# A change to a kernel

A Trainium2 kernel in raw Bass. Each change is traced through the code before it is run; then its result is given, and at the end why.

## The inputs

From the reference program:

~~~python
D_MODEL = 1024
BATCH = 1
SEQ = 2048
DEPTH = 1
GRID_W = 64
CTX_LEN = 256
RET_HEAD_DIM = 128
RET_WIDTH = D_MODEL // 2
RET_HEADS = RET_WIDTH // RET_HEAD_DIM
RET_CHUNK = 128
RET_EPS = 1e-5
ROPE_BASE = 10000.0
RWKV_HEAD_DIM = 64
RWKV_WIDTH = D_MODEL // 2
RWKV_HEADS = RWKV_WIDTH // RWKV_HEAD_DIM
DECAY_LORA = 64
ICLR_LORA = 64
GATE_LORA = 128
RWKV_EPS = 64e-5
N_EXPERTS = 16
EXPERT_FF = 1024
CAPACITY_FACTOR = 2
N_MOD = 6
NORM_EPS = 1e-6
STATE_SIZES = (RET_WIDTH, RET_WIDTH, RWKV_WIDTH, RWKV_WIDTH, DECAY_LORA, ICLR_LORA)
QUERY_SIZES = (RET_WIDTH, RET_WIDTH, RWKV_WIDTH, GATE_LORA, 2 * D_MODEL)
STATE_COLS = sum(STATE_SIZES)
IN_COLS = STATE_COLS + sum(QUERY_SIZES)
SHIFT_STATE_COLS = 2 * RWKV_WIDTH + DECAY_LORA + ICLR_LORA
SHIFT_QUERY_COLS = RWKV_WIDTH + GATE_LORA
SHIFT_COLS = SHIFT_STATE_COLS + SHIFT_QUERY_COLS
kernel_name = 'hybrid_retention_rwkv7_ecmoe_dit_layer'
_drawn_inputs = setup_inputs
def setup_inputs(seed: int = 0) -> dict:
    key = jax.random.key(seed)
    ks = iter(jax.random.split(key, 32))
    f32 = jnp.float32
    def nrm(shape, scale):
        return scale * jax.random.normal(next(ks), shape, f32)
    L, D = DEPTH, D_MODEL
    ret_init = jnp.log(-jnp.log1p(-(2.0 ** (-5.0 - jnp.arange(RET_HEADS, dtype=f32)))))
    return {
        'x': nrm((BATCH, SEQ, D), 1.0),
        'c': nrm((BATCH, D), 1.0),
        'ctx': nrm((BATCH, CTX_LEN, D), 1.0),
        'c_ctx': nrm((D,), 1.0),
        'w_mod': nrm((L, D, N_MOD * D), 0.5 * D ** -0.5),
        'b_mod': nrm((L, N_MOD * D), 0.02),
        'norm_g': 1.0 + nrm((L, 4, D), 0.05),
        'w_in': nrm((L, D, IN_COLS), D ** -0.5),
        'ret_log_decay': ret_init[None, None, :] + nrm((L, 2, RET_HEADS), 0.1),
        'ret_gn_g': 1.0 + nrm((L, RET_WIDTH), 0.05),
        'rwkv_mu': jax.random.uniform(next(ks), (L, 2, SHIFT_COLS), f32, 0.0, 0.5),
        'rwkv_k_k': 0.85 + nrm((L, RWKV_WIDTH), 0.05),
        'rwkv_k_a': 1.0 + nrm((L, RWKV_WIDTH), 0.05),
        'rwkv_r_k': nrm((L, RWKV_WIDTH), 0.1),
        'rwkv_w0': jax.random.uniform(next(ks), (L, 2, RWKV_WIDTH), f32, -6.0, 0.0),
        'rwkv_w2': nrm((L, 2, DECAY_LORA, RWKV_WIDTH), 0.5 * DECAY_LORA ** -0.5),
        'rwkv_a0': nrm((L, 2, RWKV_WIDTH), 0.1),
        'rwkv_a2': nrm((L, 2, ICLR_LORA, RWKV_WIDTH), ICLR_LORA ** -0.5),
        'rwkv_g2': nrm((L, GATE_LORA, RWKV_WIDTH), GATE_LORA ** -0.5),
        'rwkv_ln_g': 1.0 + nrm((L, RWKV_WIDTH), 0.05),
        'rwkv_ln_b': nrm((L, RWKV_WIDTH), 0.02),
        'w_br_ret': nrm((L, RET_WIDTH, D), RET_WIDTH ** -0.5),
        'w_br_rwkv': nrm((L, RWKV_WIDTH, D), RWKV_WIDTH ** -0.5),
        'w_out': nrm((L, D, D), D ** -0.5),
        'w_router': nrm((L, D, N_EXPERTS), D ** -0.5),
        'w_gate': nrm((L, N_EXPERTS, D, EXPERT_FF), D ** -0.5),
        'w_up': nrm((L, N_EXPERTS, D, EXPERT_FF), D ** -0.5),
        'w_down': nrm((L, N_EXPERTS, EXPERT_FF, D), EXPERT_FF ** -0.5),
    }
def setup_inputs(seed=0):
    import zlib
    import numpy as np
    out = dict(_drawn_inputs(seed))
    spreads = {}
    factors = {'rwkv_ln_b': 7.867, 'rwkv_a0': 3.592, 'rwkv_w2': 2.667}
    for name, (base, spread) in spreads.items():
        noise = np.random.default_rng([zlib.crc32(name.encode()), seed]).standard_normal(out[name].shape)
        drawn = base * np.exp(spread * noise) if base else spread * noise
        out[name] = jnp.asarray(drawn.astype(out[name].dtype))
    for name, factor in factors.items():
        out[name] = (out[name] * factor).astype(out[name].dtype)
    return out
~~~

## The kernel

This version passes the check below. Parts that the changes do not touch are left out, as marked.

~~~python
from contextlib import ExitStack
import numpy as np
import concourse.bass as bass
from concourse import mybir
F32 = mybir.dt.float32
F32R = mybir.dt.float32r
BF16 = mybir.dt.bfloat16
I32 = mybir.dt.int32
U32 = mybir.dt.uint32
ALU = mybir.AluOpType
ACT = mybir.ActivationFunctionType
AX = mybir.AxisListType
P = 128
D = 1024
KT = D // P
CTX, LAT = 256, 2048
# ... lines 17 to 19 left out
RH, RD = 4, 128
WH, WD = 8, 64
HALF = 512
NE, CAP, FF = 16, 256, 1024
# ... lines 24 to 27 left out
ds = bass.ds
Z_RK, Z_RV, Z_K, Z_V, Z_WA, Z_GD, Z_RQ, Z_R, Z_RG, Z_MG = 0, 4, 8, 12, 16, 17, 18, 22, 26, 30
NZ = 46
START = 1
class Room:
# ... lines 33 to 38 left out
        done = self.stack.__exit__(*a)
# ... lines 40 to 43 left out
    def sb(self, name, shape, dt=F32):
        return self.stack.enter_context(self.nc.sbuf_tensor(f"{self.tag}__{name}", list(shape), dt))
    def ps(self, name, shape, dt=F32):
        return self.stack.enter_context(self.nc.psum_tensor(f"{self.tag}__{name}", list(shape), dt))
    def sem(self, name, start=None):
        self.sems.append((self.nc.alloc_semaphore(f"{self.tag}__{name}"), self.start if start is None else start))
        return self.sems[-1][0]
    def block(self):
        for sem, start in self.sems:
# ... lines 53 to 57 left out
class Steps:
    def __init__(self, eng, sem, base=0):
        self.eng, self.sem, self.base, self.n = eng, sem, base, 0
    def done(self, ins):
        self.n += 1
        return ins.then_inc(self.sem, 1)
    def wait(self):
        self.eng.wait_ge(self.sem, self.base + self.n + START)
# ... lines 66 to 70 left out
def modulation(nc, T):
    NB, W = MOD // 512, 512
# ... lines 73 to 124 left out
        ident = room.sb("ident", [P, P])
# ... lines 126 to 139 left out
            const_in, ready = r1.sem("const_in"), r1.sem("ready")
# ... lines 141 to 299 left out
def rwkv_channels(nc, T):
    W = TOK + 1
    SEGS = [(0, CTX, 0), (CTX + 1, W, CTX)]
    with Room(nc, "rch", start=0) as room:
        sb, sem = room.sb, room.sem
        ones = sb("ones", [P, P])
# ... lines 306 to 310 left out
        X = [sb(f"X{u}", [P, W + 2]) for u in range(3)]
# ... lines 312 to 319 left out
        const_in, zeroed, keep_ok = sem("const_in"), sem("zeroed"), sem("keep_ok")
        x_in = [sem(f"x_in{u}") for u in range(3)]
        scaled, half, shifted = sem("scaled"), sem("half"), sem("shifted")
        squared, summed, rooted, ks_ok, kka_ok, recip, kkn_ok = [sem(n) for n in (
            "squared", "summed", "rooted", "ks_ok", "kka_ok", "recip", "kkn_ok")]
# ... lines 325 to 486 left out
def rwkv_chunks(nc, T):
# ... lines 488 to 490 left out
    with Room(nc, "rwc") as room:
        sb, sem = room.sb, room.sem
        ident = sb("ident", [P, P])
# ... lines 494 to 506 left out
        sg, L, D, D2, e_bk, e_rho, e_al, av, kd, bb, bon = [sb(n, [P, 4, C]) for n in (
            "sg", "L", "D", "D2", "e_bk", "e_rho", "e_al", "av", "kd", "bb", "bon")]
# ... lines 509 to 515 left out
        H = [sb(f"H{d}", [P, 4, WD]) for d in range(2)]
# ... lines 517 to 521 left out
        XB, TP, TTP = [[room.ps(f"{n}{g}", [P, 512]) for g in range(NG)] for n in ("XB", "TP", "TTP")]
# ... lines 523 to 525 left out
        const_in, const_ok, spent = sem("const_in"), sem("const_ok"), sem("spent")
# ... lines 527 to 532 left out
        S = {n: sem(n) for n in N}
# ... lines 534 to 642 left out
        def _(act):
# ... lines 644 to 674 left out
            def starts(d, at, ahead):
# ... lines 676 to 678 left out
                def turned(j):
# ... lines 680 to 752 left out
        def _(ve):
# ... lines 754 to 824 left out
            def body(i, d, at):
                e = 1 - d
                def state():
# ... lines 828 to 830 left out
                    for o in range(2):
                        r = slice(64 * o, 64 * o + 64)
                        ins = tt(H[e][r, :, :], TP[0][r, 0:256].rearrange("p (q c) -> p q c", q=4), hb[r, :, o, :], ALU.add)
# ... lines 834 to 869 left out
        def _(pe):
# ... lines 871 to 885 left out
            def pairs(q, d, at, ahead):
# ... lines 887 to 925 left out
            def inverse_seed(at):
                pe.wait_ge(S["hadd"], at("hadd") + START)
                pe.wait_ge(S["t32"], at("t32") + START)
                for g in range(NG):
# ... lines 930 to 933 left out
                    mm(TTP[g][:, :], identb[:, :], TTb[:, g, :, :].rearrange("p h c -> p (h c)"), start=True, stop=False,
                       skip_group_check=True).then_inc(S["t0m"], 1)
# ... lines 936 to 952 left out
            def right_side(e, at):
# ... lines 954 to 956 left out
                for q in range(4):
                    mm(f4(PB[0])[:, q, :], AR[e][:, q, 0, :], Hb[e][:, q, :, :].rearrange("p o c -> p (o c)"), start=(q == 0), stop=False,
                       skip_group_check=True)
                for n in range(WH):
                    m = mm(PB[0][:, WD * n:WD * n + WD], BK[e][:, n, 2, :], v_t[e][:, WD * n:WD * n + WD], start=False, stop=True,
                           skip_group_check=True)
# ... lines 963 to 981 left out
            def outputs1(e, at):
                pe.wait_ge(S["rhc"], at("rhc", 1) + START)
                for q in range(4):
                    mm(f4(PB[0])[:, q, :], Hb[e][:, q, :, :].rearrange("p o c -> p (o c)"), AR[e][:, q, 1, :], start=(q == 0), stop=False,
                       skip_group_check=True)
                for n in range(WH):
                    r = slice(64 * (n % 2), 64 * (n % 2) + 64)
                    m = mm(f4(PB[0])[r, n // 2, :], v_t[e][:, WD * n:WD * n + WD], BK[e][:, n, 3, :], start=False, stop=False,
                           skip_group_check=True)
# ... lines 991 to 996 left out
            def outputs2(e, at):
                pe.wait_ge(S["uc"], at("uc", 1) + START)
                for n in range(WH):
                    r = slice(64 * (n % 2), 64 * (n % 2) + 64)
                    m = mm(f4(PB[0])[r, n // 2, :], U[:, WD * n:WD * n + WD], BK[e][:, n, 1, :], start=False, stop=True,
                           skip_group_check=True)
                m.then_inc(S["ym"], 1)
            def state(e, at):
                pe.wait_ge(S["t32"], at("t32", 1) + START)
                for key, val in ((kappa_t, v_t[e]), (beta_t, U)):
                    for n in range(WH):
                        r, c = slice(64 * (n % 2), 64 * (n % 2) + 64), slice(WD * (n // 2), WD * (n // 2) + WD)
                        at_n = slice(WD * n, WD * n + WD)
                        m = mm(TP[0][r, c], key[e][:, at_n], val[:, at_n], start=(key is kappa_t and n < 2), stop=key is beta_t,
                               skip_group_check=True)
# ... lines 1012 to 1049 left out
def rotate(nc, T):
    with Room(nc, "rot") as room:
        sb, sem = room.sb, room.sem
# ... lines 1053 to 1057 left out
        const_in, fa, fb, fo, zero = sem("const_in"), sem("fa"), sem("fb"), sem("fo"), sem("zero")
# ... lines 1059 to 1076 left out
        def _(ve):
            ve.wait_ge(const_in, 32 + START)
            for j, (name, row, q, s, lo) in enumerate(JOBS):
                x1, x2 = x[j % 2]
# ... lines 1081 to 1092 left out
        def _(act):
            for j, (name, row, q, s, lo) in enumerate(JOBS):
# ... lines 1095 to 1097 left out
                for h in range(2):
                    if name == "kTr":
                        ins = act.activation(o[j % 2][h][:, 0:CTX], x[j % 2][h][:, 0:CTX], ACT.Copy, scale=s)
                    else:
                        ins = act.activation(o[j % 2][h][:, 0:CTX], cos[:, 0:CTX], ACT.Copy, scale=0.0)
# ... lines 1103 to 1119 left out
def retention_backward(nc, T):
    C = P
    with Room(nc, "rtb") as room:
        sb, sem = room.sb, room.sem
        ident = sb("ident", [P, P])
# ... lines 1125 to 1128 left out
        spent, const_in, setup, zeroed = sem("spent"), sem("const_in"), sem("setup"), sem("zeroed")
# ... lines 1130 to 1208 left out
def retention_forward(nc, T):
    C = P
    with Room(nc, "rtf") as room:
        sb, sem = room.sb, room.sem
        ident = sb("ident", [P, P])
# ... lines 1214 to 1222 left out
        kp, vp, s_p, o_p, rp, tp = [room.ps(n, [P, RH, C]) for n in ("kp", "vp", "s_p", "o_p", "rp", "tp")]
        spent, stats, const_in, setup, table, ready = sem("spent"), sem("stats"), sem("const_in"), sem("setup"), sem("table"), sem("ready")
# ... lines 1225 to 1316 left out
        def _(ve):
# ... lines 1318 to 1328 left out
            def body(u, f, s):
# ... lines 1330 to 1358 left out
                for h in range(RH):
                    ins = ve.tensor_scalar(on[:, h, :], o_p[:, h, :], mv[:, h, 0:1], rs[:, h:h + 1], ALU.subtract, ALU.mult)
                ins.then_inc(on_ok, 1)
            def gate(u, f):
                ve.wait_ge(o_turned, f + 1 + START)
                ve.wait_ge(y_out[u], (f - u) * 8 + START)
                for h in range(RH):
                    ins = ve.scalar_tensor_tensor(yr[u][:, h, :], tp[:, h, :], gn[:, h:h + 1], gT[u][:, h, :], ALU.mult, ALU.mult)
# ... lines 1367 to 1414 left out
def rwkv_output(nc, T):
    NL, B = LAT // P, 4
    with Room(nc, "rwo") as room:
        sb, sem = room.sb, room.sem
        ident, ln, eps = sb("ident", [P, P]), sb("ln", [P, 2, 4]), sb("eps", [P, 1])
# ... lines 1420 to 1432 left out
         wg_ok, w_ok) = [sem(n) for n in ("const_in", "spent", "be_ok", "ys_ok", "bn", "stats", "aggr", "rooted", "rec",
                                          "yc_ok", "yn_ok", "y_turned", "b_turned", "wn_ok", "wb_ok", "wg_ok", "w_ok")]
# ... lines 1435 to 1508 left out
        def _(act):
            act.wait_ge(const_in, 48 + START)
            with act.Fori(0, NL // B) as i:
                for u in range(B):
# ... lines 1513 to 1518 left out
                    for q in range(4):
                        ins = act.activation(wn[:, q, :], yp[u % 2][:, q, :], ACT.Identity, scale=ln[:, 0, q:q + 1], bias=ln[:, 1, q:q + 1])
# ... lines 1521 to 1542 left out
def branch_products(nc, T):
    W, NB, NM = 512, LAT // 512, KT
    with Room(nc, "brp") as room:
        sb, sem = room.sb, room.sem
# ... lines 1547 to 1621 left out
        def _(ve):
# ... lines 1623 to 1629 left out
            def gates(n, i):
# ... lines 1631 to 1669 left out
def mixer_output(nc, T):
    NL = LAT // P
    with Room(nc, "mxo") as room:
        sb, sem = room.sb, room.sem
# ... lines 1674 to 1676 left out
        m, x, yg, x1, xh = [[sb(f"{n}{u}", [P, KT, P] if n == "m" else [P, D]) for u in range(2)] for n in ("m", "x", "yg", "x1", "xh")]
# ... lines 1678 to 1682 left out
        (const_in, gg_ok, w_hi, w_lo, m_hi, m_lo, made, sums, rooted, rec, sums2, rooted2, rec2, yg_ok, x1_ok, xh_ok, spent) = [sem(n) for n in (
            "const_in", "gg_ok", "w_hi", "w_lo", "m_hi", "m_lo", "made", "sums", "rooted", "rec", "sums2", "rooted2", "rec2", "yg_ok",
            "x1_ok", "xh_ok", "spent")]
# ... lines 1686 to 1728 left out
        def pairs(eng, body):
# ... lines 1730 to 1813 left out
def router(nc, T):
    NL = LAT // P
    with Room(nc, "rou") as room:
        sb, sem = room.sb, room.sem
        ident, wr = sb("ident", [P, P]), sb("wr", [P, KT, NE])
# ... lines 1819 to 1821 left out
        affT = sb("affT", [NE, LAT])
        tp = [room.ps(f"tp{u}", [P, KT, P]) for u in range(2)]
        lg, ap = [[room.ps(f"{n}{u}", s) for u in range(2)] for n, s in (("lg", [P, NE]), ("ap", [NE, P]))]
        x_in = [sem(f"x_in{u}") for u in range(2)]
        (const_in, spent, turned, h_ok, h_rest, made, mx_ok, ex_ok, den_ok, af_ok, a_turned, a_ok, out) = [sem(n) for n in (
            "const_in", "spent", "turned", "h_ok", "h_rest", "made", "mx_ok", "ex_ok", "den_ok", "af_ok", "a_turned", "a_ok", "out")]
        block = room.block()
        @block.sync
        def _(sp):
            sp.dma_start(ident[:, :], T["ident"]).then_inc(const_in, 16)
            sp.dma_start(wr[:, :, :], T["w_router"][0].rearrange("(k p) e -> p k e", p=P)).then_inc(const_in, 16)
            for u in range(2):
                sp.dma_start(x[u][:, :], T["xh"][u * P:(u + 1) * P, :]).then_inc(x_in[u], 16)
            with sp.Fori(0, NL // 2 - 1) as i:
                for u in range(2):
                    at = sp.snap(i * (2 * P) + (2 + u) * P)
                    sp.wait_ge(turned, sp.snap(i * 2 + (u + 1) + START))
                    sp.sem_inc(spent, 1)
                    sp.dma_start(x[u][:, :], T["xh"][ds(at, P), :]).then_inc(x_in[u], 16)
            sp.wait_ge(a_ok, NL + START)
            sp.dma_start(T["affT"], affT[:, :]).then_inc(out, 16)
            sp.wait_ge(out, 16 + START)
        def ahead(eng, move, soft):
            move(0, 0)
            with eng.Fori(0, NL // 2 - 1) as i:
# ... lines 1847 to 1853 left out
        def _(pe):
            pe.wait_ge(const_in, 16 * 2 + START)
            def turn(u, n):
                pe.wait_ge(x_in[u], (n - u) * 8 + 16 + START)
                if not isinstance(n, int):
                    for moved in (h_ok, h_rest):
                        pe.wait_ge(moved, n - 1 + START)
                for k in range(KT):
                    t = pe.transpose(tp[u][:, k, :], x[u][:, k * P:(k + 1) * P], ident[:, :])
                t.then_inc(turned, 1)
# ... lines 1864 to 1872 left out
            def back(u, i, n):
                pe.wait_ge(af_ok, n + 1 + START)
                pe.wait_ge(a_ok, i * 2 + START)
                pe.transpose(ap[u][:, :], af[u][:, :], ident[:, :]).then_inc(a_turned, 1)
            with pe.Fori(0, NL // 2 - 1) as i:
# ... lines 1878 to 1886 left out
        def _(act):
            def move(u, n):
                act.wait_ge(turned, n + 1 + START)
                act.wait_ge(made, max(n - 1, 0) + START if isinstance(n, int) else n - 1 + START)
                act.activation(h[u][:, 0:KT // 2, :], tp[u][:, 0:KT // 2, :], ACT.Copy).then_inc(h_ok, 1)
            def soft(u, n):
                act.wait_ge(mx_ok, n + 1 + START)
                act.wait_ge(af_ok, n + START)
                act.activation(ex[u][:, :], lg[u][:, :], ACT.Exp, bias=mx[:, :], accum_out=den[:, :]).then_inc(ex_ok, 1)
                act.wait_ge(a_turned, n + 1 + START)
                act.activation(affT[:, ds(n * P, P)], ap[u][:, :], ACT.Copy).then_inc(a_ok, 1)
            ahead(act, move, soft)
        @block.vector
        def _(ve):
            def move(u, n):
                ve.wait_ge(turned, n + 1 + START)
                ve.wait_ge(made, max(n - 1, 0) + START if isinstance(n, int) else n - 1 + START)
                ve.tensor_copy(h[u][:, KT // 2:KT, :], tp[u][:, KT // 2:KT, :]).then_inc(h_rest, 1)
            def soft(u, n):
                ve.wait_ge(made, n + 1 + START)
                ve.wait_ge(ex_ok, n + START)
                ve.tensor_reduce(mx[:, :], lg[u][:, :], AX.X, ALU.max, negate=True).then_inc(mx_ok, 1)
                ve.wait_ge(ex_ok, n + 1 + START)
                ve.reciprocal(rden[:, :], den[:, :]).then_inc(den_ok, 1)
                ve.wait_ge(den_ok, n + 1 + START)
                ve.wait_ge(a_turned, max(n - 1, 0) + START if isinstance(n, int) else n - u + START)
                ve.tensor_scalar(af[u][:, :], ex[u][:, :], rden[:, 0:1], None, ALU.mult).then_inc(af_ok, 1)
# ... lines 1914 to 2064 stand in the diff
    ZEROED = 8 * (LAT // P)
    with Room(nc, "exp") as room:
        sb, sem = room.sb, room.sem
        ident, zero = sb("ident", [P, P]), sb("zero", [P, D])
        slots, gates = sb("slots", [P, NE, 2], I32), sb("gates", [P, NE, 2])
        raw = [sb(f"raw{s}", [P, KT, W]) for s in range(2)]
        wh, wl = [[sb(f"{n}{s}", [P, KT, W], F32R) for s in range(2)] for n in ("wh", "wl")]
        xg = [sb(f"xg{t}", [P, D]) for t in range(2)]
        xh, xl = sb("xh", [P, KT, CAP], F32R), sb("xl", [P, KT, CAP], F32R)
        sg, hv = sb("sg", [P, 2, W]), sb("hv", [P, 2, W])
        hh, hl = sb("hh", [P, 8, CAP], F32R), sb("hl", [P, 8, CAP], F32R)
        rows = [[sb(f"rows{u}{t}", [P, D]) for t in range(2)] for u in range(2)]
        offs = [[sb(f"offs{u}{t}", [P, 1], I32) for t in range(2)] for u in range(2)]
        gsc = [sb(f"gsc{u}", [P, 2]) for u in range(2)]
        acc = [room.ps(f"acc{a}", [P, 2, W]) for a in range(3)]
        tp = room.ps("tp", [P, KT, P])
        w_in = [sem(f"w_in{s}") for s in range(2)]
        x_in, added = [[sem(f"{n}{s}", start=0) for s in range(2)] for n in ("x_in", "added")]
        (const_in, zero_ok, w_hi, w_lo, made, turned, x_hi, x_lo, silu_ok, hid_ok, h_turned, h_hi, h_lo, rows_ok,
         lists_ok, spent, spent_v) = [sem(n) for n in ("const_in", "zero_ok", "w_hi", "w_lo", "made", "turned",
                                              "x_hi", "x_lo", "silu_ok", "hid_ok", "h_turned", "h_hi", "h_lo", "rows_ok", "lists_ok", "spent", "spent_v")]
        wx = T["w_x"]
        moe = T["moe"]
        hid_t = tp[:, :, :].rearrange("p (m t) c -> p m (t c)", t=2)
        block = room.block()
        def experts_of(eng, body):
            with eng.Fori(0, NE // 2) as i:
                for u in range(2):
                    body(u, i, i * 2 + u)
# ... lines 2094 to 2101 stand in the diff
                for s in range(2):
                    chunk = sp.snap((i * 2 + (2 + s)) % ALL)
                    sp.wait_ge(w_lo, sp.snap(i * 2 + (s + 1) + START))
                    sp.sem_inc(spent, 1)
                    sp.dma_start(raw[s][:, :, :], wx[ds(chunk, 1)]).then_inc(w_in[s], 16)
            for s in range(2):
                sp.wait_ge(w_in[s], 16 * (ALL // 2 + 1) + START)
        @block.gpsimd
        def _(gp):
            gp.memset(zero[:, :], 0.0).then_inc(zero_ok, 1)
            gp.wait_ge(zero_ok, 1 + START)
            def gather(u):
                for t in range(2):
                    gp.indirect_dma_start(xg[t][:, :], None, T["xh"], bass.IndirectOffsetOnAxis(offs[u][t][:, 0:1], 0)).then_inc(x_in[t], 16)
            gp.wait_ge(lists_ok, 4 + START)
            gather(0)
            for n in range(LAT // P):
                gp.dma_start(moe[n * P:(n + 1) * P, :], zero[:, :]).then_inc(added[n % 2], 16)
            for u in range(2):
                gp.wait_ge(added[u], ZEROED)
            def body(u, i, n):
                gp.wait_ge(turned, n * 2 + 2 + START)
                gp.sem_inc(spent, 1)
                gp.wait_ge(lists_ok, n * 4 + 8 + START)
                gp.sem_inc(spent, 1)
                gather(1 - u)
                gp.wait_ge(rows_ok, n * 2 + 3 + START)
                gp.sem_inc(spent, 1)
                gp.wait_ge(added[1 - u], i * 32 + 32 * u + ZEROED)
                gp.sem_inc(spent, 1)
                for t in range(2):
                    gp.indirect_dma_start(moe, bass.IndirectOffsetOnAxis(offs[u][t][:, 0:1], 0), rows[u][t][:, :], None,
                                          compute_op=ALU.add).then_inc(added[u], 16)
            experts_of(gp, body)
            for u in range(2):
                gp.wait_ge(added[u], 16 * NE + ZEROED)
            for t in range(2):
                gp.wait_ge(x_in[t], 16 * (NE + 1))
        @block.tensor
        def _(pe):
            def turn(t, n):
                pe.wait_ge(x_in[t], n * 16 + 16)
                pe.wait_ge(x_lo, n * 2 + t + START)
                for k in range(KT):
                    m = pe.transpose(tp[:, k, :], xg[t][:, k * P:(k + 1) * P], ident[:, :])
                m.then_inc(turned, 1)
            def turn_hidden(h, n):
                pe.wait_ge(hid_ok, n * 2 + (h + 1) + START)
                pe.wait_ge(h_lo, n * 2 + h + START)
                for m in range(4):
                    for t in range(2):
                        last = pe.transpose(tp[:, 2 * m + t, :], hv[:, t, m * P:(m + 1) * P], ident[:, :])
                last.then_inc(h_turned, 1)
# ... lines 2155 to 2162 left out
            def body(u, i, n):
                pe.wait_ge(x_lo, n * 2 + 2 + START)
                free = [(hid_ok, n * 2), (rows_ok, n * 2), (rows_ok, n * 2 + 1), (silu_ok, n * 2 + 1), (hid_ok, n * 2 + 1), (silu_ok, n * 2 + 2)]
                for j in range(NC):
# ... lines 2167 to 2169 left out
                    if j < 4:
                        for t in range(2):
                            mm = token_rows(a, s, t, 0, 8, xh, xl)
# ... lines 2173 to 2191 left out
        def _(act):
            def move(t, n):
                act.wait_ge(turned, n * 2 + (t + 1) + START)
                act.activation(xh[:, :, t * P:(t + 1) * P], tp[:, :, :], ACT.Copy).then_inc(x_hi, 1)
# ... lines 2196 to 2205 left out
            def body(u, i, n):
                for j in range(NC):
# ... lines 2208 to 2224 left out
                    else:
                        half = j - 4
                        act.wait_ge(added[u], i * 32 + ZEROED)
                        for t in range(2):
                            ins = act.activation(rows[u][t][:, half * W:(half + 1) * W], acc[j % 3][:, t, :], ACT.Copy, scale=gsc[u][:, t:t + 1])
# ... lines 2230 to 2232 left out
        def _(ve):
            def lists(v, n):
# ... lines 2235 to 2275 left out
def output(nc, T):
    NL, B, W = LAT // (2 * P), 4, 2
    with Room(nc, "out") as room:
        sb, sem = room.sb, room.sem
# ... lines 2280 to 2284 left out
        const_in, gg_ok, sums, rooted, rec, mn_ok, o_ok, spent = [sem(n) for n in ("const_in", "gg_ok", "sums", "rooted", "rec", "mn_ok", "o_ok", "spent")]
        block = room.block()
        pairs = lambda t, at: t[ds(at, W * P), :].rearrange("(p s) d -> p s d", s=W)
        @block.sync
        def _(sp):
            def load(u, at):
                sp.dma_start(m[u][:, :, :], pairs(T["moe"], at)).then_inc(rows_in[u], 16)
                sp.dma_start(x[u][:, :, :], pairs(T["x1"], at)).then_inc(rows_in[u], 16)
            load(0, 0)
            sp.dma_start(g2[:, :], T["mod_rows"][0:1, 5 * D:6 * D].to_broadcast([P, D])).then_inc(const_in, 16)
            sp.dma_start(ng[:, :], T["norm_g"][0, 3:4, :].to_broadcast([P, D])).then_inc(const_in, 16)
            for u in range(1, B):
                load(u, u * W * P)
            with sp.Fori(0, NL // B - 1) as i:
                for u in range(B):
# ... lines 2300 to 2302 left out
                    sp.sem_inc(spent, 1)
                    sp.dma_start(pairs(T["out"], here), o[u][:, :, :]).then_inc(out[u], 16)
                    load(u, at)
            for u in range(B):
                sp.wait_ge(o_ok, (NL - B + 1 + u) * W + START)
                sp.dma_start(pairs(T["out"], LAT + (u - B) * W * P), o[u][:, :, :]).then_inc(out[u], 16)
# ... lines 2309 to 2311 left out
        def _(act):
            act.wait_ge(gg_ok, 1 + START)
            with act.Fori(0, NL // B) as i:
                for u in range(B):
                    act.wait_ge(rows_in[u], i * 32 + 32 + START)
                    act.wait_ge(sums, i * (B * W) + u * W + START)
                    for s in range(W):
                        act.activation(sq[s][:, :], m[u][:, s, :], ACT.Square, accum_out=ss[u][:, s:s + 1]).then_inc(sums, 1)
# ... lines 2320 to 2323 left out
        def _(ve):
# ... lines 2325 to 2328 left out
            with ve.Fori(0, NL // B) as i:
                for u in range(B):
# ... lines 2331 to 2338 left out
                    for s in range(W):
                        ve.wait_ge(mn_ok, n * W + (s + 1) + START)
                        ve.tensor_tensor(o[u][:, s, :], mn[s][:, :], x[u][:, s, :], ALU.add).then_inc(o_ok, 1)
def shape_constants():
    f = np.float32
    out = {"ident": np.eye(P, dtype=f)}
    t = np.arange(LAT)
    inv = 10000.0 ** (-np.arange(32, dtype=f) / 32)
    ang = np.concatenate([(t // 64)[:, None] * inv, (t % 64)[:, None] * inv], -1).astype(f)
    out["cosT"] = np.tile(np.cos(ang).T, (2, 1)).astype(f)
    out["sinT"] = np.tile(np.sin(ang).T, (2, 1)).astype(f)
    s, u = np.arange(P)[:, None], np.arange(P)[None, :]
    quad, level, first = np.zeros((P, 2, 4, P), f), np.zeros((P, 2, 6, P), f), np.zeros((P, 2, P), f)
# ... lines 2352 to 2363 left out
    out["head_ones"] = np.kron(np.eye(2), np.ones((64, 64))).astype(f)
    out["head_ones2"] = np.repeat(np.eye(2, dtype=f), 64, 0)
    out["ident2"] = np.tile(np.eye(64, dtype=f), (2, 1))
    scanm = np.ones((P, 4, P), f)
    scanm[:, :, 0] = 0
    out["scanm"] = scanm
    out["tail_pos"] = np.stack([P - 1 - np.arange(P), np.arange(P)], 1).astype(f)
    rel = np.zeros((P, 6, P), f)
    rel[:, 0], rel[:, 1] = np.maximum(u - s, 0), np.maximum(s - u, 0)
    rel[:, 2], rel[:, 3] = u >= s, s >= u
    rel[:, 4], rel[:, 5] = u + 1, P - u
    out["rel"] = rel
# ... lines 2376 to 2382 stand in the diff
    out["token_ids"] = ids
    return out
INPUTS = ("c", "c_ctx", "b_mod", "norm_g", "ret_log_decay", "ret_gn_g", "rwkv_mu", "rwkv_k_k", "rwkv_k_a", "rwkv_r_k", "rwkv_w0",
          "rwkv_w2", "rwkv_a0", "rwkv_a2", "rwkv_g2", "rwkv_ln_g", "rwkv_ln_b", "w_br_ret", "w_br_rwkv", "w_out", "w_router")
# ... lines 2387 to 2393 stand in the diff
    return np.concatenate([pairs, np.arange(HALF, q0), q0 + 3 * HALF + np.arange(P), q0 + pairs, q0 + 2 * HALF + np.arange(HALF),
                           q0 + HALF + np.arange(HALF), q0 + 3 * HALF + P + np.arange(2 * D)])
def layout(a):
    out = {n: a[n] for n in INPUTS}
    out["w_mod"] = a["w_mod"][0].reshape(KT, P, MOD // 512, 512).transpose(2, 1, 0, 3)
    out["tokens"] = np.concatenate([a["ctx"][0], a["x"][0]])
    w = a["w_in"][0][:, columns()].reshape(KT, P, NZ, P).transpose(2, 1, 0, 3)
    out["w_z"] = np.concatenate([w, np.zeros((2, P, KT, P), w.dtype)])
    g, u, d = [a[n][0].reshape(NE, 8, P, 2, 512).transpose(0, 3, 2, 1, 4) for n in ("w_gate", "w_up", "w_down")]
    out["w_x"] = np.stack([g[:, 0], u[:, 0], g[:, 1], u[:, 1], d[:, 0], d[:, 1]], 1).reshape(NE * 6, P, 8, 512)
    out.update(shape_constants())
    return {n: np.ascontiguousarray(v) for n, v in out.items()}
STAGES = (modulation, projection, rwkv_channels, rwkv_chunks, rotate, retention_backward, retention_forward, rwkv_output,
          branch_products, mixer_output, router, choose, experts, output)
def build(nc, arrays):
    T = {n: nc.dram_tensor(f"in_{n}", list(v.shape), I32 if v.dtype == np.int32 else F32, kind="ExternalInput").ap()
# ... lines 2410 to 2416 stand in the diff
def kernel(**inputs):
    import concourse.bacc as bacc
    from concourse.bass_utils import run_bass_kernel_spmd
    arrays = layout({n: np.asarray(v) for n, v in inputs.items()})
    nc = bacc.Bacc("TRN2", target_bir_lowering=False, num_devices=1)
    build(nc, arrays)
    nc.finalize()
    res = run_bass_kernel_spmd(nc, [{f"in_{n}": v for n, v in arrays.items()}], core_ids=[0])
    return res.results[0]["out"].reshape(1, LAT, D)
~~~

## The check

Each version is built for the chip and then run in the instruction-level simulator with its race detector on. The run must end, and the outputs must be finite and agree with the reference within bounds. A version can fail by a data race, a semaphore race, a deadlock, NaN or inf, wrong values, a read of memory that it has not written, or a refusal by the build. The simulator fills memory that was never written with NaN and refuses most reads of bytes that still belong to an earlier tile.

## Change 1, to the kernel above

~~~diff
--- before.py
+++ after.py
@@ -1914,151 +1914,180 @@
             ahead(ve, move, soft)
 def choose(nc, T):
     SEG = LAT // 8
-    NBITS = 30
-    CH = LAT // P
+    ROUNDS = 15
+    HI, LO, NF = 32, 8, 5
+    MAGIC = 1.5 * 2.0 ** 23
     with Room(nc, "cho") as room:
         sb, sem = room.sb, room.sem
         A = sb("A", [P, SEG])
-        bits = sb("bits", [P, NBITS], I32)
+        bits = sb("bits", [P, ROUNDS, 3], I32)
         ident, same, before = sb("ident", [P, P]), sb("same", [P, P]), sb("before", [P, P])
         iota, ids = sb("iota", [P, CAP]), sb("ids", [P, 2, P, 2])
-        iota16 = sb("iota16", [P, CAP], BF16)
-        ge = sb("ge", [P, SEG])
-        t, cand = sb("t", [P, 1], I32), sb("cand", [P, 1], I32)
-        cnt, kept = sb("cnt", [P, 1]), sb("kept", [P, 1])
+        iota16 = sb("iota16", [P, HI], BF16)
+        ge = sb("ge", [P, 3, SEG], BF16)
+        work = [sb(f"work{u}", [P, 4]) for u in range(2)]
+        t, cand = sb("t", [P, 1]), sb("cand", [P, 3], I32)
+        cnt = sb("cnt", [P, 4])
         gt, eq, pre, ok, pick, sel, run, posm = [sb(n, [P, SEG]) for n in ("gt", "eq", "pre", "ok", "pick", "sel", "run", "posm")]
         ones = sb("ones", [P, SEG])
-        cg, ce, cs, need, thr, base = [sb(n, [P, 1]) for n in ("cg", "ce", "cs", "need", "thr", "base")]
-        posT, affT = sb("posT", [P, 2, P]), sb("affT", [P, 2, P])
+        need, thr, base = [sb(n, [P, 1]) for n in ("need", "thr", "base")]
+        affT = sb("affT", [P, 2, P])
         rest = [sb(f"rest{j}", [P, 2, P]) for j in range(2)]
-        info = sb("info", [P, 2, P, 5], BF16)
-        hot = [sb(f"hot{u}", [P, CH, CAP], BF16) for u in range(2)]
-        slots, gates = sb("slots", [P, NE, 2], I32), sb("gates", [P, NE, 2])
-        tot = room.ps("tot", [P, 4])
-        tp = room.ps("tp", [P, 2, 2, P])
-        res = [room.ps(f"res{u}", [P, 2, 8]) for u in range(2)]
-        const_in, out = sem("const_in"), sem("out")
-        (cand_ok, ge_ok, cnt_ok, tot_ok, kept_ok, t_ok, step, summed, turned, moved, hot_ok, found, read, info_ok) = [sem(n) for n in (
-            "cand_ok", "ge_ok", "cnt_ok", "tot_ok", "kept_ok", "t_ok", "step", "summed", "turned", "moved", "hot_ok", "found",
-            "read", "info_ok")]
-        f32 = lambda a: a[:, :].bitcast(F32)
-        listed = sem("listed")
-        parts, two = sb("parts", [P, NE, 2, 5]), sb("two", [P, NE, 2])
+        info = sb("info", [P, NF, 2, P], BF16)
+        shift, big, hi = [sb(n, [P, 2, P]) for n in ("shift", "big", "hi")]
+        hib, lob = sb("hib", [P, 2, P], BF16), sb("lob", [P, 2, P], BF16)
+        hot_hi = sb("hot_hi", [P, 2, P, HI], BF16)
+        hot_lo = sb("hot_lo", [P, 2, P, LO], BF16)
+        told = sb("told", [P, 2, P, NF, LO], BF16)
+        parts, two = sb("parts", [P, 4, NF, LO]), sb("two", [P, 4, LO])
+        slots, gates = sb("slots", [P, 4, LO], I32), sb("gates", [P, 4, LO])
+        tot = room.ps("tot", [P, 8])
+        tp, posT = room.ps("tp", [P, 2, P]), room.ps("posT", [P, 2, P])
+        res = room.ps("res", [P, 4, NF, LO])
+        const_in, a_in, out = sem("const_in"), sem("a_in"), sem("out")
+        (cand_ok, cnt_ok, tot_ok, kept_ok, t_ok, step, prep, summed, a_turned, turned, hot_ok, told_ok, found, listed) = [sem(n) for n in (
+            "cand_ok", "cnt_ok", "tot_ok", "kept_ok", "t_ok", "step", "prep", "summed", "a_turned", "turned", "hot_ok", "told_ok", "found", "listed")]
+        f32 = lambda a: a.bitcast(F32)
         block = room.block()
         @block.sync
         def _(sp):
-            for dst, name in ((ident, "ident"), (same, "same_expert"), (before, "segments_before"), (iota, "iota"), (bits, "bits")):
+            sp.dma_start(A[:, :], T["affT"].rearrange("e (s c) -> (e s) c", s=8)).then_inc(a_in, 16)
+            sp.dma_start(bits[:, :, :], T["bits"]).then_inc(a_in, 16)
+            for dst, name in ((same, "same_expert"), (ident, "ident"), (before, "segments_before"), (iota, "iota")):
                 sp.dma_start(dst[:, :], T[name]).then_inc(const_in, 16)
             sp.dma_start(ids[:, :, :, :], T["token_ids"]).then_inc(const_in, 16)
-            sp.dma_start(A[:, :], T["affT"].rearrange("e (s c) -> (e s) c", s=8)).then_inc(const_in, 16)
-            sp.wait_ge(listed, 1 + START)
-            sp.dma_start(T["slots"], slots[:, :, :]).then_inc(out, 16)
-            sp.dma_start(T["gates"], gates[:, :, :]).then_inc(out, 16)
+            sp.wait_ge(listed, 2 + START)
+            sp.dma_start(T["slots"].rearrange("e (a l) -> (e a) l", l=LO).rearrange("(g p) l -> p g l", p=P), slots[:, :, :]).then_inc(out, 16)
+            sp.dma_start(T["gates"].rearrange("e (a l) -> (e a) l", l=LO).rearrange("(g p) l -> p g l", p=P), gates[:, :, :]).then_inc(out, 16)
             sp.wait_ge(out, 32 + START)
         @block.vector
         def _(ve):
-            st = Steps(ve, step)
-            ve.wait_ge(const_in, 16 * 7 + START)
-            ve.memset(t[:, :], 0)
-            st.done(ve.memset(ones[:, :], 1.0))
+            st, pr = Steps(ve, step), Steps(ve, prep)
+            ve.memset(ones[:, :], 1.0)
+            st.done(ve.memset(work[0][:, :], 0.0))
+            ve.wait_ge(a_in, 32 + START)
             st.wait()
-            with ve.Fori(0, NBITS) as i:
-                ve.wait_ge(t_ok, i + START)
-                ve.tensor_tensor(cand[:, :], t[:, :], bits[:, ds(i, 1)], ALU.bitwise_or).then_inc(cand_ok, 1)
+            def prepare(i):
+                if i == 0:
+                    ve.wait_ge(const_in, 80 + START)
+                    pr.done(ve.tensor_copy(iota16[:, :], iota[:, 0:HI]))
+                if i == 1:
+                    pr.done(ve.tensor_copy(info[:, 0, :, :], ids[:, :, :, 0]))
+                if i == 2:
+                    pr.done(ve.tensor_copy(info[:, 1, :, :], ids[:, :, :, 1]))
+                if i == 3:
+                    ve.wait_ge(a_turned, 1 + START)
+                    pr.done(ve.tensor_copy(affT[:, :, :], tp[:, :, :]))
+                src = (affT, rest[0], rest[1])
+                if i in (4, 6, 8):
+                    pr.wait()
+                    pr.done(ve.tensor_copy(info[:, 2 + (i - 4) // 2, :, :], src[(i - 4) // 2][:, :, :]))
+                if i in (5, 7):
+                    pr.wait()
+                    j = (i - 5) // 2
+                    pr.done(ve.tensor_tensor(rest[j][:, :, :], src[j][:, :, :], info[:, 2 + j, :, :], ALU.subtract))
+            for i in range(ROUNDS):
+                u = i % 2
+                now = work[u][:, 0:1]
+                if i:
+                    ve.wait_ge(t_ok, i + START)
+                ve.tensor_tensor(cand[:, :], now.bitcast(I32).to_broadcast([P, 3]), bits[:, i, :], ALU.bitwise_or).then_inc(cand_ok, 1)
                 ve.wait_ge(cand_ok, i + 1 + START)
-                ve.tensor_scalar(ge[:, :], A[:, :], f32(cand), None, ALU.is_ge).then_inc(ge_ok, 1)
-                ve.wait_ge(ge_ok, i + 1 + START)
-                ve.wait_ge(tot_ok, i + START)
-                ve.tensor_reduce(cnt[:, :], ge[:, :], AX.X, ALU.add).then_inc(cnt_ok, 1)
+                if i:
+                    ve.wait_ge(tot_ok, i + START)
+                for j in range(3):
+                    last = ve.tensor_scalar(ge[:, j, :], A[:, :], f32(cand[:, j:j + 1]), 0.0, ALU.is_ge, ALU.add, accum_out=cnt[:, j:j + 1])
+                last.then_inc(cnt_ok, 1)
+                prepare(i)
                 ve.wait_ge(tot_ok, i + 1 + START)
-                ve.scalar_tensor_tensor(kept[:, :], tot[:, 0:1], float(CAP), f32(cand), ALU.is_ge, ALU.mult).then_inc(kept_ok, 1)
+                ve.scalar_tensor_tensor(work[u][:, 1:4], tot[:, 0:3], float(CAP), f32(cand[:, :]), ALU.is_ge, ALU.mult).then_inc(kept_ok, 1)
                 ve.wait_ge(kept_ok, i + 1 + START)
-                ve.tensor_tensor(f32(t), f32(t), kept[:, :], ALU.max).then_inc(t_ok, 1)
-            ve.wait_ge(t_ok, NBITS + START)
-            st.done(ve.tensor_scalar(gt[:, :], A[:, :], f32(t), None, ALU.is_gt))
-            st.done(ve.tensor_scalar(eq[:, :], A[:, :], f32(t), None, ALU.is_equal))
+                to = work[1 - u][:, 0:1] if i < ROUNDS - 1 else t[:, :]
+                ve.tensor_reduce(to, work[u][:, :], AX.X, ALU.max).then_inc(t_ok, 1)
+            ve.wait_ge(t_ok, ROUNDS + START)
+            ve.wait_ge(tot_ok, ROUNDS + START)
+            ve.tensor_scalar(gt[:, :], A[:, :], t[:, 0:1], 0.0, ALU.is_gt, ALU.add, accum_out=cnt[:, 0:1]).then_inc(summed, 1)
+            ve.tensor_scalar(eq[:, :], A[:, :], t[:, 0:1], 0.0, ALU.is_equal, ALU.add, accum_out=cnt[:, 1:2]).then_inc(summed, 1)
+            ve.wait_ge(summed, 2 + START)
+            st.done(ve.tensor_tensor_scan(pre[:, :], ones[:, :], eq[:, :], 0.0, ALU.mult, ALU.add))
+            ve.wait_ge(tot_ok, ROUNDS + 1 + START)
+            st.done(ve.tensor_scalar(need[:, :], tot[:, 4:5], -1.0, float(CAP), ALU.mult, ALU.add))
             st.wait()
-            ve.tensor_reduce(cg[:, :], gt[:, :], AX.X, ALU.add).then_inc(summed, 1)
-            ve.tensor_reduce(ce[:, :], eq[:, :], AX.X, ALU.add).then_inc(summed, 1)
-            st.done(ve.tensor_tensor_scan(pre[:, :], ones[:, :], eq[:, :], 0.0, ALU.mult, ALU.add))
-            ve.wait_ge(tot_ok, NBITS + 1 + START)
-            st.done(ve.tensor_scalar(need[:, :], tot[:, 1:2], -1.0, float(CAP), ALU.mult, ALU.add))
+            st.done(ve.tensor_tensor(thr[:, :], need[:, :], tot[:, 5:6], ALU.subtract))
             st.wait()
-            st.done(ve.tensor_tensor(thr[:, :], need[:, :], tot[:, 2:3], ALU.subtract))
-            st.wait()
-            st.done(ve.tensor_scalar(ok[:, :], pre[:, :], thr[:, 0:1], None, ALU.is_le))
-            st.wait()
-            st.done(ve.tensor_tensor(pick[:, :], ok[:, :], eq[:, :], ALU.mult))
+            st.done(ve.scalar_tensor_tensor(pick[:, :], pre[:, :], thr[:, 0:1], eq[:, :], ALU.is_le, ALU.mult))
             st.wait()
             st.done(ve.tensor_tensor(sel[:, :], pick[:, :], gt[:, :], ALU.add))
             st.wait()
-            ve.tensor_reduce(cs[:, :], sel[:, :], AX.X, ALU.add).then_inc(summed, 1)
+            ve.tensor_reduce(cnt[:, 2:3], sel[:, :], AX.X, ALU.add).then_inc(summed, 1)
             st.done(ve.tensor_tensor_scan(run[:, :], ones[:, :], sel[:, :], 0.0, ALU.mult, ALU.add))
-            ve.wait_ge(tot_ok, NBITS + 2 + START)
-            st.done(ve.tensor_copy(base[:, :], tot[:, 3:4]))
+            ve.wait_ge(tot_ok, ROUNDS + 2 + START)
+            st.done(ve.tensor_copy(base[:, :], tot[:, 6:7]))
             st.wait()
             st.done(ve.scalar_tensor_tensor(ok[:, :], run[:, :], base[:, 0:1], sel[:, :], ALU.add, ALU.mult))
             st.wait()
             ve.tensor_scalar(posm[:, :], ok[:, :], 1.0, None, ALU.subtract).then_inc(summed, 1)
             ve.wait_ge(turned, 1 + START)
-            ve.tensor_copy(posT[:, :, :], tp[:, 0, :, :]).then_inc(moved, 1)
-            ve.tensor_copy(affT[:, :, :], tp[:, 1, :, :]).then_inc(moved, 1)
-            st.done(ve.tensor_copy(iota16[:, :], iota[:, :]))
-            ve.tensor_copy(info[:, :, :, 0:2], ids[:, :, :, :]).then_inc(info_ok, 1)
-            ve.wait_ge(moved, 2 + START)
-            for j, src in enumerate((affT, rest[0], rest[1])):
-                st.done(ve.tensor_copy(info[:, :, :, 2 + j], src[:, :, :]))
+            st.done(ve.tensor_scalar(shift[:, :, :], posT[:, :, :], 1.0 / LO, -0.4375, ALU.mult, ALU.add))
+            st.wait()
+            st.done(ve.tensor_scalar(big[:, :, :], shift[:, :, :], MAGIC, None, ALU.add))
+            st.wait()
+            st.done(ve.tensor_scalar(hi[:, :, :], big[:, :, :], MAGIC, None, ALU.subtract))
+            st.wait()
+            st.done(ve.tensor_copy(hib[:, :, :], hi[:, :, :]))
+            st.done(ve.scalar_tensor_tensor(lob[:, :, :], hi[:, :, :], -float(LO), posT[:, :, :], ALU.mult, ALU.add))
+            st.wait()
+            pr.wait()
+            for h in range(2):
+                st.done(ve.tensor_tensor(hot_lo[:, h, :, :], lob[:, h, :, None].to_broadcast([P, P, LO]),
+                                         iota16[:, None, 0:LO].to_broadcast([P, P, LO]), ALU.is_equal))
                 st.wait()
-                if j < 2:
-                    st.done(ve.tensor_tensor(rest[j][:, :, :], src[:, :, :], info[:, :, :, 2 + j], ALU.subtract))
-                    st.wait()
-            ve.sem_inc(info_ok, 1)
-            def mark(u, i, n):
-                ve.wait_ge(found, i * 2 + START)
-                for c in range(CH):
-                    ins = ve.tensor_scalar(hot[u][:, c, :], iota16[:, :], posT[:, c % 2, ds(n * 8 + c // 2, 1)], None, ALU.is_equal)
-                ins.then_inc(hot_ok, 1)
-            with ve.Fori(0, NE // 2) as i:
-                for u in range(2):
-                    n = i * 2 + u
-                    mark(u, i, n)
-                    ve.wait_ge(found, n + 1 + START)
-                    ve.tensor_copy(parts[:, ds(n, 1), :, :], res[u][:, None, :, 0:5]).then_inc(read, 1)
-            ve.wait_ge(read, NE + START)
-            st.done(ve.scalar_tensor_tensor(slots[:, :, :], parts[:, :, :, 0], float(P), parts[:, :, :, 1], ALU.mult, ALU.add))
-            st.done(ve.tensor_tensor(two[:, :, :], parts[:, :, :, 2], parts[:, :, :, 3], ALU.add))
+                for j in range(NF):
+                    ve.tensor_tensor(told[:, h, :, j, :], hot_lo[:, h, :, :], info[:, j, h, :, None].to_broadcast([P, P, LO]),
+                                     ALU.mult).then_inc(told_ok, 1)
+                ve.tensor_tensor(hot_hi[:, h, :, :], hib[:, h, :, None].to_broadcast([P, P, HI]),
+                                 iota16[:, None, :].to_broadcast([P, P, HI]), ALU.is_equal).then_inc(hot_ok, 1)
+            ve.wait_ge(found, 1 + START)
+            st.done(ve.tensor_copy(parts[:, :, :, :], res[:, :, :, :]))
             st.wait()
-            st.done(ve.tensor_tensor(gates[:, :, :], two[:, :, :], parts[:, :, :, 4], ALU.add))
+            ve.scalar_tensor_tensor(slots[:, :, :], parts[:, :, 0, :], float(P), parts[:, :, 1, :], ALU.mult, ALU.add).then_inc(listed, 1)
+            st.done(ve.tensor_tensor(two[:, :, :], parts[:, :, 2, :], parts[:, :, 3, :], ALU.add))
             st.wait()
-            ve.sem_inc(listed, 1)
+            ve.tensor_tensor(gates[:, :, :], two[:, :, :], parts[:, :, 4, :], ALU.add).then_inc(listed, 1)
         @block.tensor
         def _(pe):
-            pe.wait_ge(const_in, 16 * 7 + START)
-            with pe.Fori(0, NBITS) as i:
+            pe.wait_ge(const_in, 80 + START)
+            pe.wait_ge(a_in, 32 + START)
+            for h in range(2):
+                m = pe.transpose(tp[:, h, :], A[:, h * P:(h + 1) * P], ident[:, :])
+            m.then_inc(a_turned, 1)
+            for i in range(ROUNDS):
                 pe.wait_ge(cnt_ok, i + 1 + START)
-                pe.wait_ge(kept_ok, i + START)
-                pe.matmul(tot[:, 0:1], same[:, :], cnt[:, :], start=True, stop=True).then_inc(tot_ok, 1)
+                if i:
+                    pe.wait_ge(kept_ok, i + START)
+                pe.matmul(tot[:, 0:3], same[:, :], cnt[:, 0:3], start=True, stop=True).then_inc(tot_ok, 1)
             pe.wait_ge(summed, 2 + START)
-            pe.matmul(tot[:, 1:2], same[:, :], cg[:, :], start=True, stop=True)
-            pe.matmul(tot[:, 2:3], before[:, :], ce[:, :], start=True, stop=True).then_inc(tot_ok, 1)
+            pe.wait_ge(kept_ok, ROUNDS + START)
+            pe.matmul(tot[:, 4:5], same[:, :], cnt[:, 0:1], start=True, stop=True)
+            pe.matmul(tot[:, 5:6], before[:, :], cnt[:, 1:2], start=True, stop=True).then_inc(tot_ok, 1)
             pe.wait_ge(summed, 3 + START)
-            pe.matmul(tot[:, 3:4], before[:, :], cs[:, :], start=True, stop=True).then_inc(tot_ok, 1)
+            pe.matmul(tot[:, 6:7], before[:, :], cnt[:, 2:3], start=True, stop=True).then_inc(tot_ok, 1)
             pe.wait_ge(summed, 4 + START)
             for h in range(2):
-                pe.transpose(tp[:, 0, h, :], posm[:, h * P:(h + 1) * P], ident[:, :])
-                m = pe.transpose(tp[:, 1, h, :], A[:, h * P:(h + 1) * P], ident[:, :])
+                m = pe.transpose(posT[:, h, :], posm[:, h * P:(h + 1) * P], ident[:, :])
             m.then_inc(turned, 1)
-            pe.wait_ge(info_ok, 2 + START)
-            with pe.Fori(0, NE // 2) as i:
-                for u in range(2):
-                    n = i * 2 + u
-                    pe.wait_ge(hot_ok, n + 1 + START)
-                    pe.wait_ge(read, i * 2 + START)
-                    for h in range(2):
-                        for c in range(CH):
-                            m = pe.matmul(res[u][:, h, 0:5], hot[u][:, c, h * P:(h + 1) * P], info[:, c % 2, ds(n * 8 + c // 2, 1), :],
-                                          start=(c == 0), stop=(c == CH - 1))
-                    m.then_inc(found, 1)
+            for g in range(4):
+                for h in range(2):
+                    if g == 0:
+                        pe.wait_ge(told_ok, NF * (h + 1) + START)
+                        pe.wait_ge(hot_ok, h + 1 + START)
+                    for s in range(8):
+                        for q in range(4):
+                            c = (4 * g + q) * 8 + s
+                            m = pe.matmul(res[32 * q:32 * q + 32, g, :, :].rearrange("p f l -> p (f l)"), hot_hi[:, h, c, :],
+                                          told[:, h, c, :, :].rearrange("p f l -> p (f l)"), start=(h == 0 and s == 0), stop=(h == 1 and s == 7),
+                                          skip_group_check=True)
+            m.then_inc(found, 1)
 def experts(nc, T):
     NC, W = 6, 512
     ALL = NE * NC
@@ -2094,8 +2123,9 @@
         @block.sync
         def _(sp):
             sp.dma_start(ident[:, :], T["ident"]).then_inc(const_in, 16)
-            sp.dma_start(slots[:, :, :], T["slots"]).then_inc(const_in, 16)
-            sp.dma_start(gates[:, :, :], T["gates"]).then_inc(const_in, 16)
+            with nc.allow_non_contiguous_dma("token lists, pairs of slots over partitions"):
+                sp.dma_start(slots[:, :, :], T["slots"].rearrange("e (p t) -> p e t", t=2)).then_inc(const_in, 16)
+                sp.dma_start(gates[:, :, :], T["gates"].rearrange("e (p t) -> p e t", t=2)).then_inc(const_in, 16)
             for s in range(2):
                 sp.dma_start(raw[s][:, :, :], wx[s]).then_inc(w_in[s], 16)
             with sp.Fori(0, ALL // 2) as i:
@@ -2376,7 +2406,7 @@
     out["same_expert"] = (s // 8 == u // 8).astype(f)
     out["segments_before"] = ((s // 8 == u // 8) & (s < u)).astype(f)
     out["iota"] = np.tile(np.arange(CAP, dtype=f), (P, 1))
-    out["bits"] = np.tile(1 << np.arange(29, -1, -1, dtype=np.int32), (P, 1))
+    out["bits"] = np.tile(np.arange(1, 4, dtype=np.int32)[None, :] << np.arange(28, -1, -2, dtype=np.int32)[:, None], (P, 1, 1))
     ids = np.zeros((P, 2, P, 2), f)
     ids[..., 0] = (np.arange(P) % 8 * 2)[None, None, :] + np.arange(2)[None, :, None]
     ids[..., 1] = np.arange(P)[:, None, None]
@@ -2387,7 +2417,7 @@
 SCRATCH = {"mod_rows": [2, MOD], "zT": [NZ * P, TOK], "kS": [HALF, TOK], "kkn": [HALF, TOK], "kka": [HALF, TOK], "vS": [HALF, TOK],
            "rS": [HALF, TOK], "rrk": [HALF, TOK], "gT": [HALF, LAT], "waS": [P, TOK], "y": [2, HALF, TOK], "bonus": [2, TOK, WH],
            "kTr": [HALF, TOK], "qTr": [HALF, TOK], "Rb": [NT, P, RH, P], "yrT": [HALF, LAT], "ywT": [HALF, LAT], "mixT": [D, LAT],
-           "x1": [LAT, D], "xh": [LAT, D], "affT": [NE, LAT], "gates": [P, NE, 2], "moe": [LAT, D]}
+           "x1": [LAT, D], "xh": [LAT, D], "affT": [NE, LAT], "gates": [NE, CAP], "moe": [LAT, D]}
 def columns():
     q0 = 4 * HALF + P
     pairs = np.arange(HALF).reshape(2, 2, 2, 64).transpose(0, 2, 1, 3).reshape(-1)
@@ -2410,7 +2440,7 @@
          for n, v in arrays.items()}
     for n, shape in SCRATCH.items():
         T[n] = nc.dram_tensor(f"s_{n}", shape, F32).ap()
-    T["slots"] = nc.dram_tensor("s_slots", [P, NE, 2], I32).ap()
+    T["slots"] = nc.dram_tensor("s_slots", [NE, CAP], I32).ap()
     T["out"] = nc.dram_tensor("out", [LAT, D], F32, kind="ExternalOutput").ap()
     for stage in STAGES:
         stage(nc, T)
~~~

### Trace

1. The hunks in order.
 - `choose`: the 30-trip bit loop becomes 15 unrolled rounds of three candidates. `work`, `cand`, `cnt` and `bits` are reshaped. `hot`/`res` become `hot_hi`, `hot_lo`, `told` and one `res` of [P,4,5,8]. `tp` and `posT` are PSUM tensors. Semaphores `a_in`, `prep`, `a_turned` and `told_ok` are new; `listed` goes to 2.
 - `experts`: `slots` and `gates` load through "e (p t) -> p e t".
 - `bits` becomes [P,15,3]; the scratch `gates` and `slots` become [NE, CAP].

2. Bits. `np.arange(28, -1, -2)` has 15 entries, 28 to 0, each with 1, 2, 3 shifted. The largest is 3<<28 = 805306368, within int32. Two bits a round cover bits 29 to 0, the same 30 bits as before. The OR'd candidates increase with j, so the maximum of `now` and the candidates whose count reaches 256 is the right prefix. Rejected candidates multiply to 0.

3. Input waits. `a_in` takes A and bits, 32. `const_in` takes four names plus ids, 80. DVE waits `a_in, 32 + START` before the rounds and `const_in, 80 + START` in `prepare(0)`; PE waits for both. The DVE wait in `prepare(0)` follows `cnt_ok`, but it depends only on DMAs, so no cycle forms.

4. Round 0. `work[0]` is zeroed and `st.wait()` asks 1 + START. `cand` reads column 0, then `cand_ok` 1 is awaited. Three `tensor_scalar` write `cnt` 0 to 2, the last raising `cnt_ok`; VectorE is a strict FIFO in the Trainium skill's PSUM page, and the read-after-write that could be stale on one engine has its own wait each time. PE writes `tot[:, 0:3]`; DVE waits `tot_ok` 1, fills `work[0][:, 1:4]`, waits `kept_ok` 1, and reduces all four columns into `work[1][:, 0:1]`.

5. Rounds 1, 7, 14. Is `work[1]` read with unwritten columns? Round 1 writes columns 1:4 before the reduction, and round 0 wrote column 0, awaited by `t_ok, 1 + START`. Round 7 rewrites `cnt` after `tot_ok, 7 + START`, so matmul 6 has read it; matmul 7 waits `kept_ok, 7 + START`, so DVE has read `tot` of round 6. Round 14 sends the result to `t`, and `t_ok` 15 guards its first reading. These handoffs are ordered both ways.

6. `prepare`. Counts go 1 to 9 over trips 0 to 8. Trip 3 waits `a_turned`, raised after both PE transposes into `tp`. Trip 4 writes info row 2 from `affT`; trip 5 subtracts it into `rest[0]`; 6 and 8 give rows 3 and 4, and 7 gives `rest[1]`. `pr.wait()` precedes each dependent read, and again precedes `told`. Rows 0 and 1 hold integers below 128, exact in bf16.

7. Does trip 3's read of `tp` collide with PE writing `tot`? The matmul of round 3 may indeed run then. They are separate tensors, so the question is whether 32 bytes of `tot` share a bank with `tp`. The earlier version placed a 16-byte `tot` ahead of a 2048-byte `tp`, whose transposes of 512 bytes would have crossed a bank at byte 2048 had they been packed at byte 16. That supports `tp` having started on a bank there; whether a 1024-byte `tp` gets its own bank rests on the allocator, which is not printed. A residual risk.

8. After the rounds. `cnt` columns 0 and 1 are rewritten after `tot_ok, ROUNDS + START`. PE waits `summed` 2 and `kept_ok` 15 before columns 4 and 5 of `tot`, so no DVE read of that bank is live. `need` and `thr` follow `tot_ok` 16. `thr` is awaited before `pick`, which precedes `summed` 3, so the write of column 6 comes after both reads. `base` follows `tot_ok` 17. `pick` reads `pre`, covered by the step count.

9. Positions. `posm` is -1 or 0 to 255. For 8a + b, `shift` is a + b/8 - 0.4375, within 0.4375 of a, so adding and subtracting 1.5 * 2^23 in separate fp32 instructions gives a. For -1 it is -0.5625, rounding to -1, which matches none of the 0 to 31 of `iota16`. `lob` is then b, exact in bf16. The instruction for `lob` takes `hi` from SBUF and only `posT` from PSUM, within VectorE's one PSUM tensor input.

10. One-hot writes. `hot_lo` for half h is awaited by `st.wait()` before the five products. PE waits `told_ok` 5 and `hot_ok` 1 for h = 0, then 10 and 2 for h = 1. The waits stand under `g == 0`, but g = 0 runs both halves, so later g inherit them.

11. The packed matmuls. The stationary operand is [128,32], the moving one [128,40], both bf16; the output is 32 partitions at 0, 32, 64 or 96. Is 96 legal? The Trainium skill's TensorE page lists 0/32/64/96 as tile positions, the output's start partition being the column tile. `res` is 640 bytes a partition, inside a bank.

12. Can `start` destroy a partial sum? Its zero region is the bank times the written quadrant, as the PSUM page states. For g = 0 each q starts at h = 0, s = 0 in its own quadrant; the 16 products of a q finish before g = 1 starts there. That later start clears bits, not data. All tiles are column tiles with full K, so no two row tiles meet in the bank. The old code likewise read `res` after a second start in its bank, so the simulator accepts such a read.

13. Output. `parts` follows `found`. Partition 32q + a, block g, column l is expert 4g + q, slot 8a + l. The DRAM row is g * 128 + p = (4g + q) * 32 + a, which agrees. Every slot has one selected token, so each sum has one nonzero term; all 256 ids lie in 0 to 2047. `listed` rises once after slots and once after gates, and SP waits for 2, then `out` 32.

14. `experts` load. Partition p takes slots 2p and 2p + 1 of each expert into the same [P,NE,2] tiles, gates with the same mapping. Only the order within an expert changes, and the expert sums do not depend on it. The three increments of 16 on `const_in` are unchanged; the reading waits there are left out.

15. Space and operands. `told` is 20480 bytes, `hot_hi` 16384, `hot_lo` 4096; about ten planes of 1024 bytes and the rest leave the sum far below 208 KiB. `ge` is bf16, but counts accumulate into fp32 `cnt`. Broadcast operands use unit dims expanded by `to_broadcast`, giving zero steps along the free dims only. Whether the builder objects to any of these forms is not shown, but no stated rule is broken.

16. Weighing. No fault was followed to failure. The riskiest new access is the 64-per-block accumulation into `res` quadrants, closed by `start=(h == 0 and s == 0)` with g outermost and `skip_group_check=True`. The remaining doubts are the bank of `tp` beside `tot` and builder acceptance of the column tile at 96. The forecast is that the version passes.

Verdict before the run: it passes the check (chance of passing: 80 in 100).

### Result

The version passed the check. It also gave the right result on a Trainium2 chip.

## Why change 1 passed

A near version failed with a data race:

~~~text
RaceCondition: Single-core race (core 0)
WRITE(cho__ge) without proper synchronization with prior op WRITE(cho__ge) which is DVE instruction #3097, but this WRITE is only synchronized with DVE instructions through #3096.
Prior Instruction I-8936 : DVE TensorScalarPtr wait:S[cho__cand_ok]>=2 out=[dt.float32@cho__ge_set:[[256, 128], [1, 256]], dt.float32@cho__cnt_set:[[4, 128], [1, 1]]] in=[dt.float32@cho__A_set:[[256, 128], [1, 256]], dt.float32@cho__cand_set:[[3, 128], [1, 1]], 0] op0=AluOpType.is_ge reverse0=False op1=AluOpType.add reverse1=False apply_transpose=False is_tensor_scalar_addr=False is_scalar_tensor_tensor=False is_tensor_tensor_scan=False negate_second_output=False 
[cut]
~~~

From that version to this one:

~~~diff
--- before.py
+++ after.py
@@ -1925,5 +1925,5 @@
         iota, ids = sb("iota", [P, CAP]), sb("ids", [P, 2, P, 2])
         iota16 = sb("iota16", [P, HI], BF16)
-        ge = sb("ge", [P, SEG])
+        ge = sb("ge", [P, 3, SEG], BF16)
         work = [sb(f"work{u}", [P, 4]) for u in range(2)]
         t, cand = sb("t", [P, 1]), sb("cand", [P, 3], I32)
@@ -1997,5 +1997,5 @@
                     ve.wait_ge(tot_ok, i + START)
                 for j in range(3):
-                    last = ve.tensor_scalar(ge[:, :], A[:, :], f32(cand[:, j:j + 1]), 0.0, ALU.is_ge, ALU.add, accum_out=cnt[:, j:j + 1])
+                    last = ve.tensor_scalar(ge[:, j, :], A[:, :], f32(cand[:, j:j + 1]), 0.0, ALU.is_ge, ALU.add, accum_out=cnt[:, j:j + 1])
                 last.then_inc(cnt_ok, 1)
                 prepare(i)
~~~

The tightest place is the three-instruction loop in each of the 15 rounds. Its `tensor_scalar` instructions run on VectorE with no wait between them, and each writes a mask into `ge` as well as a sum into `cnt`. Here they touch separate bytes: `ge[:, j, :]` and `cnt[:, j:j + 1]`. No wait between the three writes is needed.

The near version wrote every mask to `ge[:, :]`. Its message names WRITE against WRITE on `cho__ge`: the later write is synchronized with DVE only through #3096, and the earlier is #3097. The printed prior instruction waits `cand_ok` >= 2, which is round 0 (0 + 1 + START), and that wait stands just before j = 0. The second instruction is cut, so the pair is likely j = 0 and j = 1.

The rule comes from the message: two overlapping writes on VectorE need a synchronization between them. The slice by j removes the overlap; BF16 only makes the three planes 1536 bytes instead of 3072. Between rounds, `last.then_inc(cnt_ok, 1)`, the matmul and `ve.wait_ge(tot_ok, i + 1 + START)` order reuse of a plane. No printed line reads `ge`, so harm on a chip from the near version is unclear; no chip run of it is shown.

The trace in hindsight. The forecast was right, but the deciding place was not examined. Step 4 lists "Three `tensor_scalar` write `cnt` 0 to 2" and leaves out their other output, `ge`; the separate planes are what keep it right.

Step 15 is false in "about ten planes of 1024 bytes": there are 17 (`A`, `iota`, the eight from `gt` to `posm`, `ones`, `affT`, two `rest`, `shift`, `big`, `hi`). The space conclusion stands. Step 1 is false in calling `work` reshaped: the removed lines have no `work`, so it is new.

Step 7 rested on the unprinted allocator and step 14 on left-out `experts` lines. The pass settles builder acceptance of the output at partition 96 and of the broadcast forms, and no bank conflict between `tp` and `tot` was reported; the chip run gave the right result.

To carry over. When one VectorE instruction becomes several with no wait between them, check every output, including a mask kept only beside `accum_out`: each needs its own bytes, or a wait or an explicit drain between the writes.
